# A change to a kernel

A Trainium2 kernel in Tile. Each change is traced through the code before it is run; then its result is given, and at the end why.

## The inputs

From the reference program:

~~~python
D_MODEL = 1024
BATCH = 1
SEQ = 1024
DEPTH = 1
MEM_LEN = 256
EXPAND = 2
D_MIX = EXPAND * D_MODEL
GLA_HEADS = 4
GLA_HEAD_K = 128
GLA_HEAD_V = 256
GLA_KEY_WIDTH = GLA_HEADS * GLA_HEAD_K
GLA_VAL_WIDTH = GLA_HEADS * GLA_HEAD_V
GLA_LOWRANK = 16
GLA_GATE_TAU = 16.0
HGRN_HEADS = 4
HGRN_HEAD_DIM = 128
HGRN_WIDTH = HGRN_HEADS * HGRN_HEAD_DIM
LB_FLOOR = 1e-30
XATTN_HEADS = 4
XATTN_HEAD_DIM = 128
XATTN_WIDTH = XATTN_HEADS * XATTN_HEAD_DIM
SPLIT_SIZES = (GLA_KEY_WIDTH, GLA_KEY_WIDTH, GLA_VAL_WIDTH, GLA_LOWRANK,
               HGRN_WIDTH, HGRN_WIDTH, HGRN_WIDTH,
               XATTN_WIDTH,
               D_MIX)
D_IN_PROJ = 6160
CHUNK = 16
NORM_EPS = 1e-6
kernel_name = "hybrid_gla_hgrn2_memxattn_parallel_heads"
_drawn_inputs = setup_inputs
def setup_inputs(seed: int = 0) -> dict:
    key = jax.random.key(seed)
    ks = jax.random.split(key, 14)
    f32 = jnp.float32
    nrm = lambda k, shape, scale: (jax.random.normal(k, shape, f32) * scale).astype(f32)
    return {
        "x": nrm(ks[0], (BATCH, SEQ, D_MODEL), 1.0),
        "mem": nrm(ks[1], (BATCH, MEM_LEN, D_MODEL), 1.0),
        "norm_w": 1.0 + nrm(ks[2], (DEPTH, D_MODEL), 0.1),
        "w_in": nrm(ks[3], (DEPTH, D_MODEL, D_IN_PROJ), D_MODEL ** -0.5),
        "gla_w_gate_up": nrm(ks[4], (DEPTH, GLA_LOWRANK, GLA_KEY_WIDTH), GLA_LOWRANK ** -0.5),
        "gla_b_gate": nrm(ks[5], (DEPTH, GLA_KEY_WIDTH), 0.1),
        "gla_norm_w": 1.0 + nrm(ks[6], (DEPTH, GLA_HEAD_V), 0.1),
        "hgrn_lower_bounds": nrm(ks[7], (DEPTH, HGRN_WIDTH), 0.5),
        "hgrn_norm_w": 1.0 + nrm(ks[8], (DEPTH, HGRN_HEAD_DIM), 0.1),
        "mem_norm_w": 1.0 + nrm(ks[9], (DEPTH, D_MODEL), 0.1),
        "w_mem_kv": nrm(ks[10], (DEPTH, D_MODEL, 2 * XATTN_WIDTH), D_MODEL ** -0.5),
        "xattn_norm_w": 1.0 + nrm(ks[11], (DEPTH, XATTN_HEAD_DIM), 0.1),
        "w_out": nrm(ks[12], (DEPTH, D_MIX, D_MODEL), D_MIX ** -0.5),
        "final_norm_w": 1.0 + nrm(ks[13], (D_MODEL,), 0.1),
    }
def setup_inputs(seed=0):
    import zlib
    import numpy as np
    out = dict(_drawn_inputs(seed))
    spreads = {}
    factors = {'gla_b_gate': 3.395}
    for name, (base, spread) in spreads.items():
        noise = np.random.default_rng([zlib.crc32(name.encode()), seed]).standard_normal(out[name].shape)
        drawn = base * np.exp(spread * noise) if base else spread * noise
        out[name] = __import__('jax').numpy.asarray(drawn.astype(out[name].dtype))
    for name, factor in factors.items():
        out[name] = (out[name] * factor).astype(out[name].dtype)
    return out
~~~

## The kernel

This version passes the check below. Parts that the changes do not touch are left out, as marked.

~~~python
from contextlib import ExitStack
import concourse.bass as bass
import concourse.tile as tile
from concourse import mybir
from concourse.masks import make_identity
F32 = mybir.dt.float32
F32R = mybir.dt.float32r
BF16 = mybir.dt.bfloat16
I32 = mybir.dt.int32
U32 = mybir.dt.uint32
U8 = mybir.dt.uint8
AF = mybir.ActivationFunctionType
ALU = mybir.AluOpType
AX = mybir.AxisListType
PSUM = bass.MemoryType.PSUM
P = 128
S = 1024
D = 1024
M = 256
KT = D // P
NB = S // P
HALF = S // 2
RANK = 16
EPS = 1e-6
AUX = 1664
QSCALE = 128 ** -0.5
LB_FLOOR = 1e-30
TAU = 16.0
WCOL = 1024
MAGIC = float(0x5F3759DF)
DECAY_MIN = 2.0 ** -108
RANGE_MIN = 2.0 ** -106
RANGE_MAX = 2.0 ** 120
GQ, GK, GV, GLR, HQ, HF, HI, XQ, GATE = 0, 512, 1024, 2048, 2064, 2576, 3088, 3600, 4112
V_NW, V_MNW, V_B, V_LB, V_GN, V_HN, V_XN = 0, 8, 16, 20, 24, 26, 27
NVEC = 28
GROUPS = [("X", 0), ("X", 1), ("G", 0), ("G", 1), ("G", 2), ("G", 3), ("H", 0), ("H", 1)]
def etiles(group):
    kind, n = group
    return (2 * n) if kind == "G" else (8 + 2 * n) if kind == "H" else (12 + 2 * n)
def v_tiles(col, glr):
    if glr:
        return [("v", col, 272, 0, 3), ("v", col, 272, 3, 3), ("v", col, 272, 6, 2)]
    return [("v", col, 256, 0, 4), ("v", col, 256, 4, 4)]
def stream_plan():
    plan = [("mk", i) for i in range(4)] + [("mv", i) for i in range(4)]
    prev = None
    for kind, n in GROUPS:
        if kind == "X":
            plan += [("in", XQ + P * (2 * n + i)) for i in range(2)]
            if prev:
                plan += [("out", etiles(prev), h) for h in range(2)]
        elif kind == "G":
            plan += v_tiles(GV + 256 * n, n == 0)
            if prev:
                plan += [("out", etiles(prev), h) for h in range(2)]
            plan += [("in", GQ + P * n), ("in", GK + P * n)]
        else:
            plan += [("in", HF + P * (2 * n + i)) for i in range(2)]
            plan += v_tiles(HI + 256 * n, False)
            if prev:
                plan += [("out", etiles(prev), h) for h in range(2)]
            plan += [("in", HQ + P * (2 * n + i)) for i in range(2)]
        e = etiles((kind, n))
        plan += [("in", GATE + P * (e + i)) for i in range(2)]
        prev = (kind, n)
    plan += [("out", etiles(prev), h) for h in range(2)]
    return plan
PLAN = stream_plan()
class Trunk:
    def __init__(self, tc, ctx, args, robust):
        self.tc, self.nc, self.robust = tc, tc.nc, robust
        self.a = args
        tag = "r" if robust else "f"
        self.cp = ctx.enter_context(tc.tile_pool(name=tag + "c", bufs=1))
        self.sp = ctx.enter_context(tc.tile_pool(name=tag + "s", bufs=2))
        self.pp = ctx.enter_context(tc.tile_pool(name=tag + "pp", bufs=3, space=PSUM))
        self.pa = ctx.enter_context(tc.tile_pool(name=tag + "pa", bufs=1, space=PSUM))
        self.n_dma = self.n_conv = 0
        self.staged, self.ready = {}, {}
        self.pos = 0
    def t(self, tag, shape, dtype=F32, bufs=None):
        return self.sp.tile(shape, dtype, tag=tag, name=tag, **({"bufs": bufs} if bufs else {}))
    def c(self, name, shape, dtype=F32):
        return self.cp.tile(shape, dtype, tag=name, name=name)
    def ps(self, tag, shape):
        pool = self.pp if tag == "pp" else self.pa
        return pool.tile(shape, F32, tag=tag, name=tag)
    def w_dma(self, i):
        e = PLAN[i]
        st = self.t("wst", [P, WCOL], bufs=1 if self.robust else 2)
        n = e[2] * e[4] if e[0] == "v" else 1024
        self.nc.sync.dma_start(st[:, :n], self.a["w"][i, :, :n])
        self.staged[i] = (st, n)
    def w_conv(self, i):
        nc = self.nc
        st, n = self.staged.pop(i)
        hi = self.t("whi", [P, WCOL], F32R, bufs=3)
        lo = self.t("wlo", [P, WCOL], F32R, bufs=3)
        nc.scalar.copy(hi[:, :n], st[:, :n])
        nc.gpsimd.tensor_tensor(lo[:, :n], st[:, :n], hi[:, :n].bitcast(F32), op=ALU.subtract)
        self.ready[i] = (hi, lo, n)
    def w_next(self):
        i = self.pos
        self.pos += 1
        while self.n_conv <= min(i + (not self.robust and PLAN[i][0:3:2] != ("v", 272)), len(PLAN) - 1):
            if self.n_dma <= self.n_conv:
                self.w_dma(self.n_dma)
                self.n_dma += 1
            self.w_conv(self.n_conv)
            self.n_conv += 1
        if not self.robust and self.n_dma < len(PLAN):
            self.w_dma(self.n_dma)
            self.n_dma += 1
        hi, lo, n = self.ready.pop(i)
        e = PLAN[i]
        k = e[4] if e[0] == "v" else {"in": KT, "mk": KT, "mv": 2, "out": 2}[e[0]]
        return (
            hi[:, :n].rearrange("p (k n) -> p k n", k=k),
            lo[:, :n].rearrange("p (k n) -> p k n", k=k),
        )
    def mm3(self, out, lhs, rhs, first, last):
        mm = self.nc.tensor.matmul
        mm(out, lhs[0], rhs[0], start=first, stop=False)
        mm(out, lhs[0], rhs[1], start=False, stop=False)
        mm(out, lhs[1], rhs[0], start=False, stop=last)
    def rsqrt(self, out, a, n):
        nc = self.nc
        sh = self.t("rs_i", [P, 8], I32)
        t = self.t("rs_t", [P, 8])
        nc.vector.tensor_scalar(sh[:, :n], a.bitcast(I32), 1, None, op0=ALU.arith_shift_right)
        nc.vector.tensor_scalar(out.bitcast(I32), sh[:, :n], -1.0, MAGIC, op0=ALU.mult, op1=ALU.add)
        for _ in range(3):
            nc.vector.tensor_tensor(t[:, :n], out, out, op=ALU.mult)
            nc.vector.scalar_tensor_tensor(t[:, :n], t[:, :n], -0.5, a, op0=ALU.mult, op1=ALU.mult)
            nc.vector.scalar_tensor_tensor(out, t[:, :n], 1.5, out, op0=ALU.add, op1=ALU.mult)
    def good(self, src, n, op, lim):
        if self.robust:
            return
        g = self.gd[:, self.gcol : self.gcol + n]
        self.gcol += n
        self.nc.vector.tensor_scalar(g, src, lim, None, op0=op)
    def setup(self):
        nc = self.nc
        self.ident = self.c("ident", [P, P])
        self.ones = self.c("ones", [P, P])
        self.vec = self.c("vec", [P, NVEC])
        self.small = self.c("small", [P, 16])
        self.eps = self.c("eps", [P, 1])
        self.tiny64 = self.c("tiny64", [P, 64])
        self.memT = [self.t("qk", [P, 4, M], bufs=4) for _ in range(2)]
        self.hlo = self.c("hlo", [P, KT, S], F32R)
        self.hhi = self.c("hhi", [P, KT, S], F32R)
        self.acc = self.c("acc", [P, NB, D])
        for i in range(2):
            nc.sync.dma_start(self.memT[i], self.a["memT"][:, 4 * i : 4 * i + 4])
        nc.scalar.dma_start(self.vec, self.a["vec"])
        make_identity(nc, self.ident)
        nc.vector.memset(self.ones, 1.0)
        nc.vector.memset(self.eps, EPS)
        nc.vector.memset(self.tiny64, DECAY_MIN)
        if self.robust:
            self.setup_levels()
        else:
            self.mask = self.c("mask", [P, P], U32)
            self.gd = self.c("gd", [P, 72])
            self.gcol = 0
            self.scm = [self.c(f"scm{i}", [P, 2, P]) for i in range(2)]
            mf = self.t("h", [P, P], bufs=2)
            nc.vector.memset(mf, 1.0)
            nc.gpsimd.affine_select(
                mf, mf, pattern=[[1, P]], compare_op=ALU.is_ge, fill=0.0, base=0, channel_multiplier=-1
            )
            nc.vector.tensor_copy(self.mask, mf)
            for s in self.scm:
                nc.vector.memset(s, 0.0)
        lb, lm, e, r = (self.small[:, 4 * i : 4 * i + 4] for i in range(4))
        raw = self.vec[:, V_LB : V_LB + 4]
        nc.vector.tensor_tensor(e, raw, raw, op=ALU.subtract)
        nc.scalar.activation(e, e, AF.Exp)
        nc.vector.reciprocal(r, e)
        nc.vector.tensor_tensor(e, e, r, op=ALU.mult)
        nc.vector.tensor_tensor(lb, e, e, op=ALU.subtract)
        nc.vector.tensor_scalar(lm, lb, LB_FLOOR, None, op0=ALU.max)
        nc.vector.tensor_scalar(e, lb, -1.0, 1.0, op0=ALU.mult, op1=ALU.add)
        self.lb_max, self.lb_rest = lm, e
    def setup_levels(self):
# ... lines 188 to 190 left out
        gj = self.t("h", [P, P], I32, bufs=2)
        gx = self.t("qk", [P, P], bufs=4)
        ge = self.t("g", [P, S], bufs=1)[:, :P]
        gt = self.t("aux", [P, AUX], bufs=1)[:, :P]
        nc.gpsimd.iota(gi, pattern=[[1, P]], base=0, channel_multiplier=0)
        nc.gpsimd.iota(gj, pattern=[[0, P]], base=0, channel_multiplier=1)
        nc.vector.tensor_tensor(ge, gi, gj, op=ALU.is_gt)
        nc.vector.tensor_tensor(gi, gi, gj, op=ALU.bitwise_xor)
        nc.vector.tensor_copy(gx, gi)
        for l in range(8):
            m = 1 << l
            if l == 7:
                nc.vector.tensor_scalar(self.lmask[:, l], gx, 0.0, None, op0=ALU.is_equal)
            else:
                nc.vector.tensor_scalar(gt, gx, float(m), None, op0=ALU.is_ge)
                nc.vector.scalar_tensor_tensor(gt, gx, float(2 * m), gt, op0=ALU.is_lt, op1=ALU.mult)
                nc.vector.tensor_tensor(self.lmask[:, l], gt, ge, op=ALU.mult)
    def norm_T(self, raw, hi, lo, n, nwcol, halves):
        nc = self.nc
        sm = self.t("g", [P, S], bufs=1)
        for k in range(KT):
            if k == 0:
                nc.scalar.square(sm[:, :n], raw(0))
            else:
                sq = self.t("qk", [P, S], bufs=4)
                nc.scalar.square(sq[:, :n], raw(k))
                nc.vector.tensor_tensor(sm[:, :n], sm[:, :n], sq[:, :n], op=ALU.add)
        w = n // halves
        rb = self.t("aux", [P, AUX], bufs=1)
        for h in range(halves):
            sl = slice(h * w, (h + 1) * w)
            ps = self.ps("pp", [P, HALF])
            nc.tensor.matmul(ps[:, :w], self.ones, sm[:, sl], start=True, stop=True)
            ln = self.t("h", [P, HALF], bufs=2)
            nc.scalar.activation(ln[:, :w], ps[:, :w], AF.Ln, bias=self.eps, scale=1.0 / D)
            nc.scalar.activation(rb[:, sl], ln[:, :w], AF.Exp, scale=-0.5)
            nc.vector.tensor_scalar(ln[:, :w], ps[:, :w], -0.5 / D, -0.5 * EPS, op0=ALU.mult, op1=ALU.add)
            nc.vector.tensor_tensor(ln[:, :w], ln[:, :w], rb[:, sl], op=ALU.mult)
            nc.vector.tensor_tensor(ln[:, :w], ln[:, :w], rb[:, sl], op=ALU.mult)
            nc.vector.scalar_tensor_tensor(rb[:, sl], ln[:, :w], 1.5, rb[:, sl], op0=ALU.add, op1=ALU.mult)
        for k in range(KT):
            x = raw(k)
            nc.vector.scalar_tensor_tensor(
                x, x, self.vec[:, nwcol + k : nwcol + k + 1], rb[:, :n], op0=ALU.mult, op1=ALU.mult
            )
            nc.scalar.copy(hi(k), x)
            nc.gpsimd.tensor_tensor(lo(k), x, hi(k).bitcast(F32), op=ALU.subtract)
    def memory(self):
        nc = self.nc
        mhi = [self.t("mh", [P, 2, M], F32R, bufs=4) for _ in range(4)]
        mlo = [self.t("ml", [P, 2, M], F32R, bufs=4) for _ in range(4)]
        hi = lambda k: mhi[k // 2][:, k % 2]
        lo = lambda k: mlo[k // 2][:, k % 2]
        self.norm_T(lambda k: self.memT[k // 4][:, k % 4], hi, lo, M, V_MNW, 1)
        self.mk = self.t("v", [P, 8, M], bufs=1)
        self.mv = self.mk[:, 4:8].rearrange("p (a b) m -> p a (b m)", a=2)
        def key(i):
            def f():
                whi, wlo = self.w_next()
                ps = self.ps("pp", [P, HALF])
                for k in range(KT):
                    self.mm3(ps[:, :M], (whi[:, k], wlo[:, k]), (hi(k), lo(k)), k == 0, k == KT - 1)
                nc.vector.tensor_copy(self.mk[:, i], ps[:, :M])
            return f
        accs = []
        def val(i):
            def f():
                if not accs:
                    accs.extend([self.ps("pp", [P, HALF]) for _ in range(2)])
                whi, wlo = self.w_next()
                for kk in range(2):
                    k = 2 * i + kk
                    for b in range(2):
                        sl = slice(b * P, (b + 1) * P)
                        self.mm3(
                            accs[b],
                            (hi(k)[:, sl], lo(k)[:, sl]),
                            (whi[:, kk], wlo[:, kk]),
                            k == 0,
                            k == KT - 1,
                        )
                if i == 3:
                    for b in range(2):
                        nc.scalar.copy(self.mv[:, b], accs[b])
            return f
        return [key(i) for i in range(4)] + [val(i) for i in range(4)]
    def proj(self, evac):
        st = {}
        def part(h, q):
            def f():
                if h == 0 and q == 0:
                    st["w"] = self.w_next()
                if q == 0:
                    st["ps"] = self.ps("pp", [P, HALF])
                whi, wlo = st["w"]
                sl = slice(h * HALF, (h + 1) * HALF)
                for k in range(4 * q, 4 * q + 4):
                    self.mm3(
                        st["ps"], (whi[:, k], wlo[:, k]), (self.hhi[:, k, sl], self.hlo[:, k, sl]), k == 0, k == KT - 1
                    )
                if q == 1:
                    evac(st["ps"], h)
            return f
        return [part(h, q) for h in range(2) for q in range(2)]
    def proj_v(self, g, width):
        st = {}
        def blk(b):
            def f():
                if b == 0:
                    g["v"] = self.t("v", [P, NB, 256], bufs=1)
                    tiles = [self.w_next() for _ in range(3 if width > 256 else 2)]
                    st["w"] = [(hi[:, k], lo[:, k]) for hi, lo in tiles for k in range(hi.shape[1])]
                ps = self.ps("pp", [P, HALF])
                sl = slice(b * P, (b + 1) * P)
                for k in range(KT):
                    whi, wlo = st["w"][k]
                    self.mm3(
                        ps[:, :width],
                        (self.hhi[:, k, sl], self.hlo[:, k, sl]),
                        (whi, wlo),
                        k == 0,
                        k == KT - 1,
                    )
                self.nc.scalar.copy(g["v"][:, b], ps[:, :256])
                if width > 256:
                    self.nc.scalar.copy(self.glr[:, b], ps[:, 256:width])
            return f
        return [blk(b) for b in range(NB)]
    def glr_T(self):
        nc = self.nc
        def f():
            for h in range(2):
                tr = self.ps("tr", [P, 512])
                for b in range(4):
                    nc.tensor.transpose(tr[:RANK, b * P : (b + 1) * P], self.glr[:, 4 * h + b], self.ident)
                nc.vector.tensor_copy(self.glrT[:, h * HALF : (h + 1) * HALF], tr[:RANK])
        return f
    def gates_gla(self, g, n):
        nc = self.nc
        def part(h):
            def f():
                if h == 0:
                    g["g"] = [self.t("g", [P, S], bufs=1)]
                ps = self.ps("pp", [P, HALF])
                sl = slice(h * HALF, (h + 1) * HALF)
                nc.tensor.matmul(
                    ps, self.wup[:, n * P : (n + 1) * P], self.glrT[:, sl], start=True, stop=True
                )
                bias = self.vec[:, V_B + n : V_B + n + 1]
                gt = g["g"][0][:, sl]
                a = self.t("h", [P, HALF], bufs=2)
                nc.scalar.activation(a, ps, AF.Abs, bias=bias)
                nc.vector.tensor_scalar(gt, ps, bias, 0.0, op0=ALU.add, op1=ALU.min)
                nc.scalar.activation(a, a, AF.Exp, scale=-1.0)
                nc.scalar.activation(a, a, AF.Ln, bias=1.0)
                nc.vector.tensor_tensor(gt, gt, a, op=ALU.subtract)
                nc.scalar.activation(gt, gt, AF.Exp, scale=1.0 / TAU)
            return f
        return [part(0), part(1)]
    def decays(self, g, s):
        nc = self.nc
        gt = g["g"][s]
        EQ = g["EQ"]
        EK = g["EK"]
        gb = gt.rearrange("p (c h t) -> p c h t", h=2, t=64)
        qb = EQ.rearrange("p (c h t) -> p c h t", h=2, t=64)
        kb = EK.rearrange("p (c h t) -> p c h t", h=2, t=64)
        tt = self.t("T", [P, 2, NB], bufs=4)
        nc.vector.memset(kb[:, :, 0, 63:64], 1.0)
        for c in range(NB):
# ... lines 361 to 376 left out
    def check_range(self, g, s, k):
        nc = self.nc
        kb = k.rearrange("p (c h t) -> p c h t", h=2, t=64)
        r = self.t("rng", [P, 4])
        nc.vector.tensor_reduce(r[:, 0:1], kb[:, :, 0], axis=AX.XY, op=ALU.max, apply_absolute_value=True)
        nc.vector.tensor_reduce(r[:, 1:2], g["T"][s], axis=AX.XY, op=ALU.min)
        nc.vector.tensor_tensor(r[:, 2:3], r[:, 0:1], r[:, 1:2], op=ALU.mult)
        self.good(r[:, 2:3], 1, ALU.is_ge, RANGE_MIN)
    def levels(self, g, s, q, k, gt):
# ... lines 386 to 391 left out
        for h in range(2):
            hs = slice(h * HALF, (h + 1) * HALF)
            nc.vector.memset(sc[h], 0.0)
            for l in [None, 0, 1, 2, 3, 4, 5, 6, 7]:
                if l is None:
                    a, b, mi = q[:, hs], k[:, hs], 7
                else:
                    E, R = self.t("ml", [P, HALF], bufs=4), self.t("ml", [P, HALF], bufs=4)
# ... lines 400 to 437 left out
            def evac(ps, h, s=s):
                if h == 0:
                    g["Q"][s] = self.t("qk", [P, S], bufs=4)
                nc.scalar.activation(g["Q"][s][:, h * HALF : (h + 1) * HALF], ps, AF.Copy, scale=QSCALE)
# ... lines 442 to 447 left out
        first = []
        if n == 0:
            def init():
                aux = self.t("aux", [P, AUX], bufs=1)
                self.glrT = aux[:RANK, 0:1024]
                self.wup = aux[:RANK, 1024:1536]
                self.glr = aux[:, 1536:1664].rearrange("p (b r) -> p b r", r=RANK)
                nc.sync.dma_start(self.wup, self.a["wup"])
# ... lines 456 to 458 left out
        def mk_decays():
            if not self.robust:
                g["EQ"] = g["Q"][0] = self.t("qk", [P, S], bufs=4)
                g["EK"] = g["K"][0] = self.t("qk", [P, S], bufs=4)
                self.decays(g, 0)
            else:
                g["q"] = self.t("qk", [P, S], bufs=4)
                g["k"] = self.t("qk", [P, S], bufs=4)
# ... lines 467 to 470 left out
        def evq(ps, h):
            sl = slice(h * HALF, (h + 1) * HALF)
            if self.robust:
                nc.scalar.activation(g["q"][:, sl], ps, AF.Copy, scale=QSCALE)
            else:
                nc.vector.scalar_tensor_tensor(
                    g["Q"][0][:, sl], ps, QSCALE, g["EQ"][:, sl], op0=ALU.mult, op1=ALU.mult
                )
        def evk(ps, h):
            sl = slice(h * HALF, (h + 1) * HALF)
            if self.robust:
                nc.scalar.copy(g["k"][:, sl], ps)
                if h == 1:
                    self.levels(g, 0, g["q"], g["k"], g["g"][0])
            else:
                nc.vector.tensor_tensor(g["K"][0][:, sl], ps, g["EK"][:, sl], op=ALU.mult)
                if h == 1:
                    self.check_range(g, 0, g["K"][0])
# ... lines 489 to 493 left out
        first, second = [], []
# ... lines 495 to 521 left out
            def evq(ps, h, s=s):
                sl = slice(h * HALF, (h + 1) * HALF)
                if self.robust:
                    nc.scalar.copy(g["q"][s][:, sl], ps)
                    if h == 1:
                        self.levels(g, s, g["q"][s], g["k"][s], g["g"][s])
                else:
                    nc.vector.tensor_tensor(g["Q"][s][:, sl], ps, g["Q"][s][:, sl], op=ALU.mult)
            second += self.proj(evq)
        return first + self.proj_v(g, 256), second
    def step_A(self, g, c):
        nc = self.nc
        cs = slice(c * P, (c + 1) * P)
        if g["kind"] == "X":
            g.setdefault("p", {})[c] = p = [self.t(n, [P, M], bufs=2) for n in ("kT", "S")]
            sc = self.ps("sc", [P, 2, M])
            for s in range(2):
                nc.tensor.matmul(sc[:, s], g["Q"][s][:, cs], self.mk[:, 2 * g["n"] + s], start=True, stop=True)
            if c % 4 == 0:
                g.setdefault("sum", {})[c // 4] = self.t("sum", [P, 4, 2])
            mx = self.t("mx", [P, 2])
            nc.vector.tensor_reduce(mx, sc, axis=AX.X, op=ALU.max, negate=True)
            for s in range(2):
                nc.scalar.activation(
                    p[s], sc[:, s], AF.Exp, bias=mx[:, s : s + 1], accum_out=g["sum"][c // 4][:, c % 4, s : s + 1]
                )
            return
        ns = len(g["Q"])
        if not self.robust:
            sc = self.ps("sc", [P, 2, P])
            for s in range(ns):
                k, q = g["K"][s][:, cs], g["Q"][s][:, cs]
                nc.tensor.matmul(sc[:64, s], k[:, :64], q, start=True, stop=True)
                nc.tensor.matmul(sc[64:, s, 64:], k[:, 64:], q[:, 64:], start=True, stop=True)
            m = self.scm[self.scm_i % 2]
            self.scm_i += 1
            mask = self.mask.unsqueeze(1).broadcast_to([P, ns, P])
            nc.vector.copy_predicated(m[:64, :ns], mask[:64], sc[:64, :ns])
            nc.vector.copy_predicated(m[64:, :ns, 64:], mask[64:, :, 64:], sc[64:, :ns, 64:])
            g.setdefault("scm", {})[c] = [m[:, s] for s in range(ns)]
        else:
            g.setdefault("scm", {})[c] = [g["sc"][s][c // 4][:, c % 4] for s in range(ns)]
        if c < NB - 1:
            tr = self.ps("tr", [P, 2, P])
            for s in range(ns):
                nc.tensor.transpose(tr[:, s], g["K"][s][:, cs], self.ident)
            kT = self.t("kT", [P, 2, P], bufs=2)
            nc.scalar.copy(kT[:, :ns], tr[:, :ns])
            g.setdefault("kT", {})[c] = kT
# ... lines 571 to 576 left out
        tr = self.ps("tr", [P, 2, 2, P])
# ... lines 578 to 583 left out
    def step_B(self, g, c):
# ... lines 585 to 595 left out
        else:
# ... lines 597 to 602 left out
            if c < NB - 1:
# ... lines 604 to 608 left out
                Y = self.t("Y", [P, nh, w], bufs=2)
                for s in range(nh):
                    T = g["T"][s]
# ... lines 612 to 622 left out
                        nc.vector.tensor_scalar(Y[:, s], g["S"][:, s], T2, None, op0=ALU.mult)
# ... lines 624 to 637 left out
    def step_C(self, g, half):
        nc = self.nc
        nh = 1 if g["kind"] == "G" else 2
        w = 256 // nh
        n = 4 * nh
        os, ss, sums = g["o"], g["ss"], g["sum"][half] if g["kind"] == "X" else None
        sg = g["sg"]
        def norm():
            a = self.t("rs_a", [P, 8])
            r = self.t("rs_r", [P, 8])
            sv = ss.rearrange("p b h -> p (b h)")
            if g["kind"] == "X":
                iv = self.t("inv", [P, 8])
                nc.vector.reciprocal(iv, sums.rearrange("p b h -> p (b h)"))
                nc.vector.tensor_tensor(a, sv, iv, op=ALU.mult)
                nc.vector.tensor_tensor(a, a, iv, op=ALU.mult)
                nc.vector.tensor_scalar(a, a, 1.0 / w, EPS, op0=ALU.mult, op1=ALU.add)
            else:
                self.good(sv, n, ALU.is_le, RANGE_MAX)
                nc.vector.tensor_scalar(a[:, :n], sv, 1.0 / w, EPS, op0=ALU.mult, op1=ALU.add)
            self.rsqrt(r[:, :n], a[:, :n], n)
            if g["kind"] == "X":
                nc.vector.tensor_tensor(r, r, iv, op=ALU.mult)
            for b in range(4):
                for s in range(nh):
                    i = b * nh + s
                    nc.vector.tensor_scalar(os[b][:, s], os[b][:, s], r[:, i : i + 1], None, op0=ALU.mult)
        def gate(e):
            def f():
                oT = self.ps("oT", [P, HALF])
                for b in range(4):
                    ob = os[b].rearrange("p h w -> p (h w)")
                    nc.tensor.transpose(oT[:, b * P : (b + 1) * P], ob[:, e * P : (e + 1) * P], self.ident)
                col = {"G": V_GN + e, "H": V_HN, "X": V_XN}[g["kind"]]
                lo = self.t("ml", [P, HALF], F32R, bufs=4)
                hi = self.t("mh", [P, HALF], F32R, bufs=4)
                x = self.t("h", [P, HALF], bufs=2)
                nc.vector.scalar_tensor_tensor(
                    x, oT, self.vec[:, col : col + 1], sg[e, half], op0=ALU.mult, op1=ALU.mult
                )
                nc.scalar.copy(hi, x)
                nc.gpsimd.tensor_tensor(lo, x, hi.bitcast(F32), op=ALU.subtract)
                g.setdefault("m", {})[e, half] = (hi, lo)
            return f
        return [norm, gate(0), gate(1)]
    def gate_units(self, g):
        nc = self.nc
        g["sg"] = {}
        parts = []
        for e in range(2):
            def evac(ps, h, e=e):
                t = self.t("sg", [P, HALF], bufs=2 if self.robust else 4)
                nc.scalar.activation(t, ps, AF.Silu)
                g["sg"][e, h] = t
            parts.append(self.proj(evac))
        a, b = parts
        return a[:2] + b[:2], a[2:] + b[2:]
    def out_units(self, g, last):
        nc = self.nc
        st = {}
        def unit(h, b):
            def f():
                if last:
                    if not st:
                        st[0], st[1] = self.w_next(), self.w_next()
                elif h not in st:
                    st[h] = self.w_next()
                whi, wlo = st[h]
                ps = self.ps("pp", [P, HALF])
                for e in range(2):
                    hi, lo = g["m"][e, b // 4]
                    sl = slice((b % 4) * P, (b % 4 + 1) * P)
                    self.mm3(ps, (hi[:, sl], lo[:, sl]), (whi[:, e], wlo[:, e]), e == 0, e == 1)
                dst = self.acc[:, b, h * HALF : (h + 1) * HALF]
                nc.vector.tensor_tensor(dst, dst, ps, op=ALU.add)
            return f
        if not last:
            return [unit(h, b) for h in range(2) for b in range(NB)]
        fin = {}
        def square(b):
            def f():
                if b % 2 == 0:
                    fin["ss"] = self.t("fss", [P, 2])
                junk = self.t("h", [P, HALF], bufs=2).bitcast(BF16)
                nc.scalar.activation(
                    junk, self.acc[:, b], AF.Square, accum_out=fin["ss"][:, b % 2 : b % 2 + 1]
                )
            return f
        def finish(b):
            def f():
                a = self.t("rs_a", [P, 8])
                r = self.t("rs_r", [P, 8])
                nc.vector.tensor_scalar(a[:, :2], fin["ss"], 1.0 / D, EPS, op0=ALU.mult, op1=ALU.add)
                self.rsqrt(r[:, :2], a[:, :2], 2)
                for i in range(2):
                    x = self.acc[:, b + i]
                    nc.vector.scalar_tensor_tensor(x, x, r[:, i : i + 1], self.fnw, op0=ALU.mult, op1=ALU.mult)
                    nc.sync.dma_start(self.a["out"][(b + i) * P : (b + i + 1) * P, :], x)
            return f
        def init():
            self.fnw = self.t("aux", [P, AUX], bufs=1)[:, :D]
            nc.sync.dma_start(self.fnw, self.a["fnw"].broadcast_to([P, D]))
        out = [init]
        for b in range(NB):
            out += [unit(0, b), unit(1, b), square(b)]
            if b % 2:
                out.append(finish(b - 1))
        return out
    def run(self):
        nc = self.nc
        self.scm_i = 0
        self.setup()
        mem = self.memory()
        for k in range(KT):
            nc.scalar.dma_start(self.acc[:, k], self.a["xT"][:, k])
        mem[0]()
        mem[1]()
        self.norm_T(lambda k: self.acc[:, k], lambda k: self.hhi[:, k], lambda k: self.hlo[:, k], S, V_NW, 2)
        for f in mem[2:]:
            f()
        for i in range(2):
            nc.scalar.dma_start(self.acc[:, 4 * i : 4 * i + 4], self.a["x"][:, 4 * i : 4 * i + 4])
        prev, tail = None, []
        for kind, n in GROUPS:
            g = {"kind": kind, "n": n}
            first, second = getattr(self, "phase1_" + kind)(g, n)
            outs = self.out_units(prev, False) if prev else []
            if kind == "X":
                first, second = first + second, []
            seq = first + outs + second
            for i, f in enumerate(seq):
                f()
                if tail and i >= 1:
                    tail.pop(0)()
            while tail:
                tail.pop(0)()
            fill, rest = self.gate_units(g)
            if self.robust:
                for f in fill:
                    f()
                fill = []
            else:
                fill = fill + rest
            if kind == "X":
                while fill:
                    fill.pop(0)()
            pend = []
            def filler():
                if fill:
                    fill.pop(0)()
            self.step_A(g, 0)
            filler()
            for c in range(NB):
                if c + 1 < NB:
                    self.step_A(g, c + 1)
                self.step_T(g, c)
                self.step_B(g, c)
                if c == 3:
                    pend = self.step_C(g, 0)
                    if self.robust:
                        for f in pend + rest:
                            f()
                        pend = []
                filler()
                if pend and c > 3:
                    pend.pop(0)()
            while fill:
                filler()
            tail = self.step_C(g, 1)
            prev = g
        outs = self.out_units(prev, True)
        while tail:
            tail.pop(0)()
        for f in outs:
            f()
        if not self.robust:
            assert self.gcol == 72, self.gcol
    def verdict(self):
        nc = self.nc
        cnt = self.t("cnt", [1, 2], bufs=1)
        bad = self.t("bad", [1, 1], I32, bufs=1)
        ps = self.ps("pp", [P, HALF])
        nc.tensor.matmul(ps[:1, :72], self.ones[:, :1], self.gd, start=True, stop=True)
        nc.vector.tensor_reduce(cnt[:, 0:1], ps[:1, :72], axis=AX.X, op=ALU.add)
        nc.vector.tensor_scalar(cnt[:, 1:2], cnt[:, 0:1], float(72 * P), None, op0=ALU.is_lt)
        nc.vector.tensor_copy(bad, cnt[:, 1:2])
        return nc.values_load(bad, min_val=0, max_val=1)
def build(tc, args):
    with ExitStack() as ctx:
        fast = Trunk(tc, ctx, args, False)
        fast.run()
        bad = fast.verdict()
    with tc.If(bad != 0):
        with ExitStack() as ctx:
            Trunk(tc, ctx, args, True).run()
def pack(np, inputs):
    a = {k: np.ascontiguousarray(v) for k, v in inputs.items()}
    w_in, w_mem, w_out = a["w_in"][0], a["w_mem_kv"][0], a["w_out"][0]
    cols = lambda w, c, n: w[:, c : c + n].reshape(-1, P, n).transpose(1, 0, 2)
    tiles = []
    for e in PLAN:
# ... lines 839 to 879 left out
def kernel(**inputs):
# ... lines 881 to 885 left out
    args = {
        k: nc.dram_tensor(k + "_dram", v.shape, mybir.dt.from_np(v.dtype), kind="ExternalInput").ap()
        for k, v in arrays.items()
    }
    args["out"] = nc.dram_tensor("out_0_dram", (S, D), F32, kind="ExternalOutput").ap()
# ... lines 891 to 895 left out
~~~

## The check

Each version is built for the chip and then run in the instruction-level simulator with its race detector on. The run must end, and the outputs must be finite and agree with the reference within bounds. A version can fail by a data race, a semaphore race, a deadlock, NaN or inf, wrong values, a read of memory that it has not written, or a refusal by the build. The simulator fills memory that was never written with NaN and refuses most reads of bytes that still belong to an earlier tile. Tile gives a tile its slot at its first write; tiles of one tag take their slots in the order in which the code first writes them, while other ready work may be reordered; a deadlock over slots is found when the kernel is built.

## Change 1, to the kernel above

~~~diff
--- before.py
+++ after.py
@@ -46,26 +46,20 @@
     plan = [("mk", i) for i in range(4)] + [("mv", i) for i in range(4)]
     prev = None
     for kind, n in GROUPS:
+        e = etiles((kind, n))
+        gates = [("in", GATE + P * (e + i)) for i in range(2)]
+        outs = [("out", etiles(prev), h) for h in range(2)] if prev else []
         if kind == "X":
-            plan += [("in", XQ + P * (2 * n + i)) for i in range(2)]
-            if prev:
-                plan += [("out", etiles(prev), h) for h in range(2)]
+            plan += [("in", XQ + P * (2 * n + i)) for i in range(2)] + gates + outs
         elif kind == "G":
-            plan += v_tiles(GV + 256 * n, n == 0)
-            if prev:
-                plan += [("out", etiles(prev), h) for h in range(2)]
-            plan += [("in", GQ + P * n), ("in", GK + P * n)]
+            plan += v_tiles(GV + 256 * n, n == 0) + outs
+            plan += [("in", GQ + P * n), ("in", GK + P * n)] + gates
         else:
             plan += [("in", HF + P * (2 * n + i)) for i in range(2)]
-            plan += v_tiles(HI + 256 * n, False)
-            if prev:
-                plan += [("out", etiles(prev), h) for h in range(2)]
-            plan += [("in", HQ + P * (2 * n + i)) for i in range(2)]
-        e = etiles((kind, n))
-        plan += [("in", GATE + P * (e + i)) for i in range(2)]
+            plan += v_tiles(HI + 256 * n, False) + outs
+            plan += [("in", HQ + P * (2 * n + i)) for i in range(2)] + gates
         prev = (kind, n)
-    plan += [("out", etiles(prev), h) for h in range(2)]
-    return plan
+    return plan + [("out", etiles(prev), h) for h in range(2)]
 PLAN = stream_plan()
 class Trunk:
     def __init__(self, tc, ctx, args, robust):
@@ -79,6 +73,7 @@
         self.n_dma = self.n_conv = 0
         self.staged, self.ready = {}, {}
         self.pos = 0
+        self.sg_bufs = 2 if robust else 4
     def t(self, tag, shape, dtype=F32, bufs=None):
         return self.sp.tile(shape, dtype, tag=tag, name=tag, **({"bufs": bufs} if bufs else {}))
     def c(self, name, shape, dtype=F32):
@@ -140,6 +135,16 @@
         g = self.gd[:, self.gcol : self.gcol + n]
         self.gcol += n
         self.nc.vector.tensor_scalar(g, src, lim, None, op0=op)
+    def act_set(self, name):
+        self.tc.keep_in_program_order(self.nc.scalar.preload_act_table_set(name))
+    def rsqrt_act(self, out, ms, tmp):
+        nc = self.nc
+        nc.scalar.activation(tmp, ms, AF.Ln, bias=self.eps, scale=1.0 / D)
+        nc.scalar.activation(out, tmp, AF.Exp, scale=-0.5)
+        nc.vector.tensor_scalar(tmp, ms, -0.5 / D, -0.5 * EPS, op0=ALU.mult, op1=ALU.add)
+        nc.vector.tensor_tensor(tmp, tmp, out, op=ALU.mult)
+        nc.vector.tensor_tensor(tmp, tmp, out, op=ALU.mult)
+        nc.vector.scalar_tensor_tensor(out, tmp, 1.5, out, op0=ALU.add, op1=ALU.mult)
     def setup(self):
         nc = self.nc
         self.ident = self.c("ident", [P, P])
@@ -152,9 +157,12 @@
         self.hlo = self.c("hlo", [P, KT, S], F32R)
         self.hhi = self.c("hhi", [P, KT, S], F32R)
         self.acc = self.c("acc", [P, NB, D])
-        for i in range(2):
-            nc.sync.dma_start(self.memT[i], self.a["memT"][:, 4 * i : 4 * i + 4])
         nc.scalar.dma_start(self.vec, self.a["vec"])
+        self.act_set("natural_log_exp_and_others")
+        self.w_dma(0)
+        self.n_dma = 1
+        for i in range(4):
+            nc.sync.dma_start(self.memT[i // 2][:, 2 * (i % 2) : 2 * (i % 2) + 2], self.a["memT"][:, 2 * i : 2 * i + 2])
         make_identity(nc, self.ident)
         nc.vector.memset(self.ones, 1.0)
         nc.vector.memset(self.eps, EPS)
@@ -205,43 +213,62 @@
                 nc.vector.tensor_scalar(gt, gx, float(m), None, op0=ALU.is_ge)
                 nc.vector.scalar_tensor_tensor(gt, gx, float(2 * m), gt, op0=ALU.is_lt, op1=ALU.mult)
                 nc.vector.tensor_tensor(self.lmask[:, l], gt, ge, op=ALU.mult)
-    def norm_T(self, raw, hi, lo, n, nwcol, halves):
-        nc = self.nc
-        sm = self.t("g", [P, S], bufs=1)
-        for k in range(KT):
-            if k == 0:
-                nc.scalar.square(sm[:, :n], raw(0))
-            else:
-                sq = self.t("qk", [P, S], bufs=4)
-                nc.scalar.square(sq[:, :n], raw(k))
-                nc.vector.tensor_tensor(sm[:, :n], sm[:, :n], sq[:, :n], op=ALU.add)
-        w = n // halves
+    def norm_x(self):
+        nc = self.nc
         rb = self.t("aux", [P, AUX], bufs=1)
-        for h in range(halves):
-            sl = slice(h * w, (h + 1) * w)
+        for h in range(2):
+            sl = slice(h * HALF, (h + 1) * HALF)
+            sm = self.t("g", [P, S], bufs=1) if h == 0 else sm
+            for k in range(KT):
+                if k == 0:
+                    nc.scalar.square(sm[:, sl], self.acc[:, 0, sl])
+                else:
+                    sq = self.t("sg", [P, HALF], bufs=self.sg_bufs)
+                    nc.scalar.square(sq, self.acc[:, k, sl])
+                    nc.vector.tensor_tensor(sm[:, sl], sm[:, sl], sq, op=ALU.add)
             ps = self.ps("pp", [P, HALF])
-            nc.tensor.matmul(ps[:, :w], self.ones, sm[:, sl], start=True, stop=True)
+            nc.tensor.matmul(ps, self.ones, sm[:, sl], start=True, stop=True)
             ln = self.t("h", [P, HALF], bufs=2)
-            nc.scalar.activation(ln[:, :w], ps[:, :w], AF.Ln, bias=self.eps, scale=1.0 / D)
-            nc.scalar.activation(rb[:, sl], ln[:, :w], AF.Exp, scale=-0.5)
-            nc.vector.tensor_scalar(ln[:, :w], ps[:, :w], -0.5 / D, -0.5 * EPS, op0=ALU.mult, op1=ALU.add)
-            nc.vector.tensor_tensor(ln[:, :w], ln[:, :w], rb[:, sl], op=ALU.mult)
-            nc.vector.tensor_tensor(ln[:, :w], ln[:, :w], rb[:, sl], op=ALU.mult)
-            nc.vector.scalar_tensor_tensor(rb[:, sl], ln[:, :w], 1.5, rb[:, sl], op0=ALU.add, op1=ALU.mult)
-        for k in range(KT):
-            x = raw(k)
-            nc.vector.scalar_tensor_tensor(
-                x, x, self.vec[:, nwcol + k : nwcol + k + 1], rb[:, :n], op0=ALU.mult, op1=ALU.mult
-            )
-            nc.scalar.copy(hi(k), x)
-            nc.gpsimd.tensor_tensor(lo(k), x, hi(k).bitcast(F32), op=ALU.subtract)
+            self.rsqrt_act(rb[:, sl], ps, ln)
+            for k in range(KT):
+                x, hi = self.acc[:, k, sl], self.hhi[:, k, sl]
+                nc.vector.scalar_tensor_tensor(
+                    x, x, self.vec[:, V_NW + k : V_NW + k + 1], rb[:, sl], op0=ALU.mult, op1=ALU.mult
+                )
+                nc.scalar.copy(hi, x)
+                eng = nc.vector if k % 2 else nc.gpsimd
+                eng.tensor_tensor(self.hlo[:, k, sl], x, hi.bitcast(F32), op=ALU.subtract)
     def memory(self):
         nc = self.nc
         mhi = [self.t("mh", [P, 2, M], F32R, bufs=4) for _ in range(4)]
         mlo = [self.t("ml", [P, 2, M], F32R, bufs=4) for _ in range(4)]
         hi = lambda k: mhi[k // 2][:, k % 2]
         lo = lambda k: mlo[k // 2][:, k % 2]
-        self.norm_T(lambda k: self.memT[k // 4][:, k % 4], hi, lo, M, V_MNW, 1)
+        mw = [self.t("qk", [P, 4, M], bufs=4) for _ in range(2)]
+        sm = self.t("h", [P, M], bufs=2)
+        rb = self.t("aux", [P, AUX], bufs=1)
+        col = self.c("col", [P, 4])
+        for k in range(KT):
+            x, w = self.memT[k // 4][:, k % 4], mw[k // 4][:, k % 4]
+            nc.vector.tensor_scalar(w, x, self.vec[:, V_MNW + k : V_MNW + k + 1], None, op0=ALU.mult)
+            nc.scalar.copy(hi(k), w)
+            nc.vector.tensor_tensor(lo(k), w, hi(k).bitcast(F32), op=ALU.subtract)
+        for k in range(KT):
+            if k == 0:
+                nc.scalar.square(sm, self.memT[0][:, 0])
+            else:
+                sq = self.t("h", [P, M], bufs=2)
+                nc.scalar.square(sq, self.memT[k // 4][:, k % 4])
+                nc.vector.tensor_tensor(sm, sm, sq, op=ALU.add)
+        def scales():
+            ps = self.ps("tr", [P, 512])
+            nc.tensor.matmul(ps[:, :M], self.ones, sm, start=True, stop=True)
+            for b in range(2):
+                nc.tensor.matmul(
+                    ps[:, M + b : M + b + 1], sm[:, b * P : (b + 1) * P], self.ones[:, :1], start=True, stop=True
+                )
+            self.rsqrt_act(rb[:, :M], ps[:, :M], rb[:, M : 2 * M])
+            self.rsqrt_act(col[:, :2], ps[:, M : M + 2], col[:, 2:])
         self.mk = self.t("v", [P, 8, M], bufs=1)
         self.mv = self.mk[:, 4:8].rearrange("p (a b) m -> p a (b m)", a=2)
         def key(i):
@@ -250,7 +277,9 @@
                 ps = self.ps("pp", [P, HALF])
                 for k in range(KT):
                     self.mm3(ps[:, :M], (whi[:, k], wlo[:, k]), (hi(k), lo(k)), k == 0, k == KT - 1)
-                nc.vector.tensor_copy(self.mk[:, i], ps[:, :M])
+                if i == 0:
+                    scales()
+                nc.vector.tensor_tensor(self.mk[:, i], ps[:, :M], rb[:, :M], op=ALU.mult)
             return f
         accs = []
         def val(i):
@@ -271,7 +300,7 @@
                         )
                 if i == 3:
                     for b in range(2):
-                        nc.scalar.copy(self.mv[:, b], accs[b])
+                        nc.scalar.activation(self.mv[:, b], accs[b], AF.Copy, scale=col[:, b : b + 1])
             return f
         return [key(i) for i in range(4)] + [val(i) for i in range(4)]
     def proj(self, evac):
@@ -331,6 +360,7 @@
             def f():
                 if h == 0:
                     g["g"] = [self.t("g", [P, S], bufs=1)]
+                    self.act_set("natural_log_exp_and_others")
                 ps = self.ps("pp", [P, HALF])
                 sl = slice(h * HALF, (h + 1) * HALF)
                 nc.tensor.matmul(
@@ -686,7 +716,7 @@
         parts = []
         for e in range(2):
             def evac(ps, h, e=e):
-                t = self.t("sg", [P, HALF], bufs=2 if self.robust else 4)
+                t = self.t("sg", [P, HALF], bufs=self.sg_bufs)
                 nc.scalar.activation(t, ps, AF.Silu)
                 g["sg"][e, h] = t
             parts.append(self.proj(evac))
@@ -697,11 +727,8 @@
         st = {}
         def unit(h, b):
             def f():
-                if last:
-                    if not st:
-                        st[0], st[1] = self.w_next(), self.w_next()
-                elif h not in st:
-                    st[h] = self.w_next()
+                if not st:
+                    st[0], st[1] = self.w_next(), self.w_next()
                 whi, wlo = st[h]
                 ps = self.ps("pp", [P, HALF])
                 for e in range(2):
@@ -712,7 +739,7 @@
                 nc.vector.tensor_tensor(dst, dst, ps, op=ALU.add)
             return f
         if not last:
-            return [unit(h, b) for h in range(2) for b in range(NB)]
+            return [unit(h, b) for b in range(NB) for h in range(2)]
         fin = {}
         def square(b):
             def f():
@@ -725,16 +752,24 @@
             return f
         def finish(b):
             def f():
-                a = self.t("rs_a", [P, 8])
                 r = self.t("rs_r", [P, 8])
-                nc.vector.tensor_scalar(a[:, :2], fin["ss"], 1.0 / D, EPS, op0=ALU.mult, op1=ALU.add)
-                self.rsqrt(r[:, :2], a[:, :2], 2)
+                t = self.t("rs_t", [P, 8])
+                self.rsqrt_act(r[:, :2], fin["ss"], t[:, :2])
                 for i in range(2):
                     x = self.acc[:, b + i]
-                    nc.vector.scalar_tensor_tensor(x, x, r[:, i : i + 1], self.fnw, op0=ALU.mult, op1=ALU.mult)
-                    nc.sync.dma_start(self.a["out"][(b + i) * P : (b + i + 1) * P, :], x)
+                    for h in range(2):
+                        sl = slice(h * HALF, (h + 1) * HALF)
+                        if h == 0:
+                            nc.vector.scalar_tensor_tensor(
+                                x[:, sl], x[:, sl], r[:, i : i + 1], self.fnw[:, sl], op0=ALU.mult, op1=ALU.mult
+                            )
+                        else:
+                            nc.scalar.activation(x[:, sl], x[:, sl], AF.Copy, scale=r[:, i : i + 1])
+                            nc.gpsimd.tensor_tensor(x[:, sl], x[:, sl], self.fnw[:, sl], op=ALU.mult)
+                        nc.sync.dma_start(self.a["out"][(b + i) * P : (b + i + 1) * P, sl], x[:, sl])
             return f
         def init():
+            self.act_set("natural_log_exp_and_others")
             self.fnw = self.t("aux", [P, AUX], bufs=1)[:, :D]
             nc.sync.dma_start(self.fnw, self.a["fnw"].broadcast_to([P, D]))
         out = [init]
@@ -748,43 +783,50 @@
         self.scm_i = 0
         self.setup()
         mem = self.memory()
-        for k in range(KT):
-            nc.scalar.dma_start(self.acc[:, k], self.a["xT"][:, k])
+        for h in range(2):
+            for i in range(2):
+                ks, sl = slice(4 * i, 4 * i + 4), slice(h * HALF, (h + 1) * HALF)
+                nc.sync.dma_start(self.acc[:, ks, sl], self.a["xT"][:, ks, sl])
         mem[0]()
-        mem[1]()
-        self.norm_T(lambda k: self.acc[:, k], lambda k: self.hhi[:, k], lambda k: self.hlo[:, k], S, V_NW, 2)
-        for f in mem[2:]:
+        self.norm_x()
+        for f in mem[1:]:
             f()
         for i in range(2):
-            nc.scalar.dma_start(self.acc[:, 4 * i : 4 * i + 4], self.a["x"][:, 4 * i : 4 * i + 4])
-        prev, tail = None, []
-        for kind, n in GROUPS:
-            g = {"kind": kind, "n": n}
-            first, second = getattr(self, "phase1_" + kind)(g, n)
-            outs = self.out_units(prev, False) if prev else []
-            if kind == "X":
-                first, second = first + second, []
-            seq = first + outs + second
-            for i, f in enumerate(seq):
-                f()
+            nc.sync.dma_start(self.acc[:, 4 * i : 4 * i + 4], self.a["x"][:, 4 * i : 4 * i + 4])
+        groups = [{"kind": kind, "n": n} for kind, n in GROUPS]
+        phase1 = [getattr(self, "phase1_" + g["kind"])(g, g["n"]) for g in groups]
+        tail = []
+        def emit(units):
+            i = 0
+            while units:
+                units.pop(0)()
                 if tail and i >= 1:
                     tail.pop(0)()
+                i += 1
             while tail:
                 tail.pop(0)()
-            fill, rest = self.gate_units(g)
+        for i, g in enumerate(groups):
+            first, second = phase1[i]
+            prev_outs = self.out_units(groups[i - 1], False) if i else []
+            emit(first if g["kind"] == "X" else first + prev_outs + second)
+            g0, g1 = self.gate_units(g)
+            late = []
             if self.robust:
-                for f in fill:
-                    f()
-                fill = []
+                emit(g0)
+                fill, late = [], g1
+                if g["kind"] == "X":
+                    emit(prev_outs)
+            elif g["kind"] == "X":
+                emit(g0 + g1)
+                fill = prev_outs if i else phase1[i + 1][0]
             else:
-                fill = fill + rest
-            if kind == "X":
-                while fill:
-                    fill.pop(0)()
+                fill = g0 + g1
+            per = max(1, -(-len(fill) // NB))
             pend = []
             def filler():
-                if fill:
-                    fill.pop(0)()
+                for _ in range(per):
+                    if fill:
+                        fill.pop(0)()
             self.step_A(g, 0)
             filler()
             for c in range(NB):
@@ -795,21 +837,19 @@
                 if c == 3:
                     pend = self.step_C(g, 0)
                     if self.robust:
-                        for f in pend + rest:
-                            f()
-                        pend = []
+                        emit(pend + late)
                 filler()
                 if pend and c > 3:
                     pend.pop(0)()
             while fill:
                 filler()
             tail = self.step_C(g, 1)
-            prev = g
-        outs = self.out_units(prev, True)
-        while tail:
-            tail.pop(0)()
-        for f in outs:
+        last = self.out_units(groups[-1], True)
+        tail.pop(0)()
+        for i, f in enumerate(last):
             f()
+            if tail and i >= 3:
+                tail.pop(0)()
         if not self.robust:
             assert self.gcol == 72, self.gcol
     def verdict(self):
~~~

### Trace

1. Hunks in order.
 - `stream_plan`: X groups become XQ, gates, outs. G and H keep v or HF, outs, second part, gates.
 - `self.sg_bufs`: 2 or 4, tag `sg`.
 - `act_set`, `rsqrt_act`: table preload; Ln/Exp plus one Newton step.
 - `setup`: `vec` load first, `w_dma(0)`, memT in four DMAs.
 - `norm_x`: tags `aux` (1), `g` (1), `sg`, `pp` (3), `h` (2).
 - `memory`: `mw` in `qk` (4), `sm` and `sq` in `h`, `rb` in `aux`, `col`, one `tr` bank.
 - `key`, `val`: scaling moved to the evacuation.
 - `gates_gla`: a preload.
 - `gate_units`: `sg_bufs`.
 - `out_units`: both weight tiles taken at once, b-major order.
 - `finish`: halves on VectorE and on ScalarE/GpSimd, output per half.
 - `init`: a preload.
 - `run`: xT in four DMAs, `norm_x` after `mem[0]`, phase-1 lists built early, new `emit`, gate and out order.

2. Does the plan match the fast consumption? X0 takes XQ 2 and gates 2; its `fill` is `phase1[1][0]`, so X1's two XQ tiles come next. That same list is emptied by `fill.pop(0)`, so X1's `emit(first)` emits nothing but drains `tail`. Then come X1's gates, then `fill = prev_outs`, X0's outs. G0 follows with v tiles, outs of X1, GQ, GK, gates. This equals `PLAN`. Bodies of `phase1_*` are partly left out; nothing is inferred from them.

3. `setup`: `w_dma(0)` stages entry 0 and `n_dma = 1`. In `w_next`, `if self.n_dma <= self.n_conv` is 1 <= 0, false, and `w_conv(0)` pops the staged tile. No double load.

4. `scales`: `ps[:, :M]` uses bytes 0-1023 of one bank, and columns 256 and 257 follow, each with `start=True`. Does a later start destroy the first result? The Trainium skill's page on PSUM says that such a start clears bits over the bank, not data, and nothing accumulates here. The values survive. Algebra: K^T columns scale per memory position by `rb`, and V rows per partition by `col`. `sm` is folded across partitions both ways. `self.ones[:, :1]` as moving operand yields [128, 1]. Correct.

5. `aux` has one slot. Memory's `rb` is first written in `scales` at key 0, and read by keys 1, 2, 3, emitted after `norm_x`. The `rb` of `norm_x` must wait for those reads. Does key 1 need `norm_x` to finish? `norm_x` can hold two `pp` tiles (its two sums), both written by matmuls independent of its `rb`. Keys 1 to 3 use the third `pp` slot in turn and evacuate with the old `rb`. Their inputs are `mh`, `ml` and weights. Ready work may be reordered ahead of the blocked Exp, so a schedule exists. The slot page is tight but no cycle is forced.

6. `sq` in `sg`: 14 first writes over both halves, each freed by its add. In `memory`, `sm` holds one `h` slot and `sq` rotates through the other. `mw` in the robust trunk is the fourth and fifth `qk` tile after `memT` twice and `gx`; `gx` has been released by then, leaving a slot. Closed by the last read of `gx` in the level loop.

7. `norm_x` operands: the GpSimd subtract reads SBUF only. `finish`: the ScalarE scale is a [P, 1] SBUF operand, GpSimd multiplies SBUF by SBUF. All legal. `rsqrt_act` on `fin["ss"]` uses scale 1/D, bias eps, then 0.5*(ms/D+eps) times r squared, a correct Newton step.

8. Fast outs in X1: `per` = 16/8 = 2. The first filler runs b=0, the filler at c=0 runs b=1, at c=3 b=4, at c=5 b=6. Gate 0 of X1 is popped at c=5 and takes a fifth `ml`/`mh` tile, needing X0's (0, half 0), last read at b=3. Already read. Weight tiles: `st[0]`, `st[1]` plus one lookahead make three slots, and both gate tiles before them are fully consumed by `emit(g0 + g1)`. Closed for the fast trunk.

9. Robust trunk, group X1. `gate_units` returns `a[:2] + b[:2], a[2:] + b[2:]`. `emit(g0)` runs half 0 of both gate projections and calls `w_next` twice: tiles A and B of `whi` (and `wlo`). Half 1 stays in `late = g1`, and `part(1, q)` reads the same `st["w"]`. So A and B remain live until `emit(pend + late)` at c=3. Next, `if g["kind"] == "X": emit(prev_outs)`, 16 units for i=1. Its first unit runs `st[0], st[1] = self.w_next(), self.w_next()`. `hi = self.t("whi", [P, WCOL], F32R, bufs=3)`: st[0] takes the third slot, C; st[1] is a fourth live tile, E.

10. Can a slot free up for E? A and B are freed only by half-1 matmuls in g1. C is freed by `unit(0, 7)`, the last h=0 unit. All of these write a `pp` tile (3 slots). Order of `pp` first writes: unit(0,0), unit(1,0), unit(0,1), ..., unit(0,7), unit(1,7), later g1. Unit(1,0) reads `st[1]` = E, so its first write waits for E. Tiles of one tag are first written in code order, hence unit(0,1) through unit(0,7) and all g1 matmuls stand behind unit(1,0). E waits for A, B or C; each waits for a `pp` write behind unit(1,0); unit(1,0) waits for E. A closed cycle. Is reordering an escape? Only ready work with its own slot may move, and the `pp` order forbids this.

11. Did the previous order have this? There X outs came before the gates and each h took one tile in turn, with nothing consumed between g0 and `rest`. Lookahead is off for robust (`i + (not self.robust ...)` adds 0), so exactly four tiles are demanded now and no fewer. X0 escapes, since `prev_outs` is empty. G and H run outs before gates.

12. The runtime `tc.If` does not help: the robust trunk's instructions are scheduled when the kernel is built, whatever the value of `bad`. Remaining places: the last tail, `tail.pop(0)()` then pops from i=3, puts gates 0 and 1 after i=3 and i=4. `last` is init, unit(0,0), unit(1,0), square(0), unit(0,1), ...; units with b >= 4 need half 1 and come well after. Closed.

13. Weighing: the fast trunk shows no certain fault; the `aux` overlap in step 5 is only tight. The robust `whi`/`wlo` demand of four tiles on three slots is certain on every schedule and met while building. The forecast is a slot deadlock found by the build.

Verdict before the run: it deadlocks (chance of passing: 4 in 100).

### Result

The version deadlocked.

~~~text
DeadlockException: Deadlock detected!
Tile scr0_11744 (needed by I-11747, InstMemset from kernel.py::424) is waiting for a slot of tag 'scr0' (without tag= or offset=, a tile's tag is its name) of pool 'rs' (bufs=2); all of that tag's slots are held by scr0_10312, scr0_10313.
Tile scr1_18882 (needed by I-18885, InstMemset from kernel.py::424) is waiting for a slot of tag 'scr1' (without tag= or offset=, a tile's tag is its name) of pool 'rs' (bufs=2); all of that tag's slots are held by scr1_16717, scr1_16718.
Tile wst_9737 (needed by I-9738, InstDMACopy from kernel.py::88) is waiting for a slot of tag 'wst' (without tag= or offset=, a tile's tag is its name) of pool 'rs' (bufs=1); all of that tag's slots are held by wst_9216.
Tile whi_9218 (needed by I-9220, InstTensorCopy from kernel.py::95) is waiting for a slot of tag 'whi' (without tag= or offset=, a tile's tag is its name) of pool 'rs' (bufs=3); all of that tag's slots are held by whi_9146, whi_9179, whi_9212.
Tile o_9603 (needed by I-9607, InstTensorCopy from kernel.py::666) is waiting for a slot of tag 'o' (without tag= or offset=, a tile's tag is its name) of pool 'rs' (bufs=4); all of that tag's slots are held by o_9384, o_9412, o_9440, o_9469.
Tile o_9655 (needed by I-9656, InstMatmult from kernel.py::625) is waiting for a slot of tag 'o' (without tag= or offset=, a tile's tag is its name) of pool 'rpa' (bufs=1); all of that tag's slots are held by o_9597.
Tile tr_9717 (needed by I-9718, InstMatmult from kernel.py::610) is waiting for a slot of tag 'tr' (without tag= or offset=, a tile's tag is its name) of pool 'rpa' (bufs=1); all of that tag's slots are held by tr_9687.
Tile Y_9685 (needed by I-9692, InstTensorCopy from kernel.py::612) is waiting for a slot of tag 'Y' (without tag= or offset=, a tile's tag is its name) of pool 'rs' (bufs=2); all of that tag's slots are held by Y_9646, Y_9647.
[cut]
~~~

## Trying a fix

Steps 9 and 10 found it: in pool 'rs', `whi_9218` is the fourth tile, and `whi_9146`, `whi_9179`, `whi_9212` hold the three slots. The list is cut. Separately, `emit(pend + late)` lost the `pend = []` after it, so robust step C units would run twice.

~~~diff
--- before.py
+++ after.py
@@ -728,6 +728,9 @@
         def unit(h, b):
             def f():
-                if not st:
-                    st[0], st[1] = self.w_next(), self.w_next()
+                if last or not self.robust:
+                    if not st:
+                        st[0], st[1] = self.w_next(), self.w_next()
+                elif h not in st:
+                    st[h] = self.w_next()
                 whi, wlo = st[h]
                 ps = self.ps("pp", [P, HALF])
@@ -740,4 +743,6 @@
             return f
         if not last:
+            if self.robust:
+                return [unit(h, b) for h in range(2) for b in range(NB)]
             return [unit(h, b) for b in range(NB) for h in range(2)]
         fin = {}
@@ -839,4 +844,5 @@
                     if self.robust:
                         emit(pend + late)
+                        pend = []
                 filler()
                 if pend and c > 3:
~~~

Robust X1 now holds two gate tiles and one output tile, three in all; unit(0, 7) frees the third before unit(1, 0) takes its own. `PLAN` order stays. Clearing `pend` stops the second normalisation at c=4 to 6. The fast trunk keeps its order. The remaining risk is a fault behind the cut message or in left-out lines, though the fast trunk's counts look closed. Chance of passing: 77 in 100.

The patched version passed the check.

The patched version passed, though not run on a chip. It cures the deadlock: three weight tiles fit three slots. The robust trunk gives up b-major order and taking both output tiles at once, except for its last group. `pend = []` was not tested alone, and the printed result does not say whether the run entered the robust trunk, so the pass need not have exercised it. The forecast's "second normalisation at c=4 to 6" is inexact: `norm` would repeat at c=4, the two gates at c=5 and c=6.

## Why change 1 failed

The deciding rule is that tiles of one tag are first written in code order, and that a tile waits for a free slot at its first write. Both come from the stated rules of the check; the message confirms the slot count and the three holders, while the `pp` order that closes the cycle is read from the code.

Before the change the X outs ran ahead of the gates, one weight tile per `h`, all blocks of one half before the next. The first output tile could be released before the second was taken, and no gate tile was held meanwhile.

The second slip follows from the code, not from a message. `pend + late` builds a new list, so `emit` empties that list and leaves `pend` full. The later `pend.pop(0)()` would then multiply the same `os` tiles by `r` again, a wrong value wherever the robust trunk is executed. The old `pend = []` prevented it.

On a chip. The build stops while the instructions are being ordered, so no program exists and nothing reaches a chip.

The trace in hindsight. Steps 9 to 11 decided it and hold against the message. Step 2's statement that X0 takes two XQ tiles rests on the left-out body of `phase1_X`, though the plan and the patched version fit it. Step 5 left the `aux` overlap of `memory` and `norm_x` as tight; the patch does not touch those lines and the patched version builds, so the overlap forces no build deadlock. The fast-trunk order of step 8 is likewise unchanged. Step 9 follows `emit(pend + late)` but misses that `pend` is no longer cleared.

To carry over. When a change moves units that take weight tiles between the two halves of a projection, or makes one unit take two tiles at once, count the live tiles of that tag against `bufs` in every variant of the trunk. Then check whether every release stands behind the waiting unit, through data or through the first-write order of any tag. When a loop over a list becomes a helper that pops, check which list is emptied.
